# A change to a kernel

A Trainium2 kernel in raw Bass. Each change is traced through the code before it is run; then its result is given, and at the end why.

## The inputs

From the reference program:

~~~python
D_MODEL = 1024
BATCH = 1
SEQ = 512
DEPTH = 2
GRID_W = 64
CTX_LEN = 256
CHUNK = GRID_W
N_EVEN = (DEPTH + 1) // 2
N_ODD = DEPTH // 2
EPS = 1e-6
GDN_HEADS = 4
GDN_DK = 128
GDN_DV = 128
GDN_QK = GDN_HEADS * GDN_DK
GDN_V = GDN_HEADS * GDN_DV
SHORT_CONV = 3
GLA_HEADS = 4
GLA_DK = 64
GLA_DV = 128
GLA_QK = GLA_HEADS * GLA_DK
GLA_V = GLA_HEADS * GLA_DV
GLA_GATE_RANK = 16
GLA_GATE_TAU = 16.0
AB_SIZES = (GDN_QK, GDN_QK, GDN_V, GDN_V, 2 * GDN_HEADS, 2 * GDN_HEADS, GLA_QK, GLA_QK, GLA_V, GLA_V, 2 * GLA_GATE_RANK)
AB_SPLITS = tuple(sum(AB_SIZES[: i + 1]) for i in range(len(AB_SIZES) - 1))
AB_WIDTH = sum(AB_SIZES)
MIX_WIDTH = GDN_V + GLA_V
HY_ORDER = 2
HY_SHORT = 3
HY_EMB = 33
HY_BANDS = (HY_EMB - 1) // 2
HY_HIDDEN = 64
HY_MIN_DECAY = math.log(1e-2) / 1.5
HY_MAX_DECAY = math.log(1e-2) / 0.3
HY_SHIFT = 0.05
D_FF = -(-8 * D_MODEL // (3 * 256)) * 256
D_FF_2 = 2816
FFN_RES_SCALE = 0.5
RMS_EPS = 1e-6
PLE_DIM = 256
QBLK = 128
A_HEADS = 8
B_HEADS = 8
def setup_inputs(seed=0):
    out = dict(first_inputs(seed))
    for name, value in second_inputs(seed + 1).items():
        if name != "x":
            out[name + "_2"] = value
    return out
def setup_inputs(seed=0):
    import zlib
    import numpy as np
    out = dict(_drawn_inputs(seed))
    spreads = {}
    factors = {'c_ctx': 3.422,
     'norm1_w': 6.455,
     'norm2_w': 6.483,
     'gdn_norm_w': 8.0,
     'gla_gate_b': 8.0,
     'gla_norm_w': 8.0,
     'hy_pos_b1': 3.112,
     'hy_freq': 8.0,
     'ple_norm_2': 200.0,
     'ev_sinks_2': 18.161,
     'ev_cq_norm_2': 8.0,
     'ev_ckv_norm_2': 6.489,
     'ffb_norm_2': 8.0,
     'od_b_f_2': 22.44,
     'od_w_in_2': 5.12,
     'od_w_out_2': 5.211}
    for name, (base, spread) in spreads.items():
        noise = np.random.default_rng([zlib.crc32(name.encode()), seed]).standard_normal(out[name].shape)
        drawn = base * np.exp(spread * noise) if base else spread * noise
        out[name] = jnp.asarray(drawn.astype(out[name].dtype))
    for name, factor in factors.items():
        out[name] = (out[name] * factor).astype(out[name].dtype)
    return out
~~~

## The kernel

This version passes the check below. Parts that the changes do not touch are left out, as marked.

~~~python
import math
import numpy as np
import concourse.bass as bass
from concourse import mybir
from concourse.alu_op_type import AluOpType as ALU
F32 = mybir.dt.float32
F32R = mybir.dt.float32r
I32 = mybir.dt.int32
ACT = mybir.ActivationFunctionType
AX = mybir.AxisListType
D = 1024
L = 512
# ... lines 13 to 17 left out
K = 1024
BASE = 16512
R0 = 82 * K
# ... lines 21 to 43 left out
    def put(self, name, *keys, n=1):
        s = self.sem(name)
        self.count[name] += n
        self.newest = (name, self.count[name])
        for key in keys:
            assert key not in self.value, key
            self.value[key] = self.newest
        return s, n
# ... lines 52 to 54 left out
    def at(self, key):
        if key in self.value:
            name, v = self.value[key]
        elif self.known:
            name, v = self.known[key]
        else:
            name, v = "unknown", 1
        return self.sem(name), v
    def now(self):
        name, v = self.newest
        return self.sems[name], v
# ... lines 66 to 68 left out
        self.held, self.turn, self.bank = {}, {}, {}
# ... lines 70 to 73 left out
        before = self.held.get(i)
        self.held[i] = group
        assert group not in self.bank, group
        self.bank[group] = i
        return self.psum[i], before
    def of(self, group):
        return self.psum[self.bank[group] if group in self.bank else self.known.get(group, 0)]
# ... lines 81 to 88 left out
    def add(self, key, name, lead, r0, nk, c0, ncols, split=True):
        c = Chunk(len(self.list), len(self.split) if split else None, (name, lead), r0, nk, c0, ncols)
        self.list.append(c)
        if split:
            self.split.append(c)
        assert key not in self.by, key
        self.by[key] = c
# ... lines 96 to 113 left out
        ("a1", "ffa_w_gate_up_2", "ffa_w_gate_up_2", FF, "ffa_w_down_2", (1,)),
        ("b1", "ffb_w_gate_up_2", "ffb_w_gate_up_2", FF, "ffb_w_down_2", (1,)))
LATE = {"n5": ("ffa", 0), "n7": ("ffb", 0), "n8": ("ple", 0), "n9": ("ffa", 1), "n11": ("ffb", 1), "n12": ("ple", 1),
        "n6": ("mix", 0), "n10": ("mix", 1)}
EARLY = ("n1", "n2", "n3", "n13")
# ... lines 119 to 124 stand in the diff
    def mod(upto):
        x = done[0]
        if x < upto:
            i, cc = MODS[x]
            W.add(("mod", x), "mod_w", (i,), 0, 8, cc * 256, 256, False)
            done[0] += 1
    def lin(st, name, kt, c0, ncols, upto=0):
        for cc in range(0, ncols, 256):
# ... lines 133 to 135 left out
    def ffn(i):
        st, wg, wu, uoff, wd, lead = FFNS[i]
        for part, c0, nch in FFN_PARTS:
# ... lines 139 to 141 left out
            for cc in range(4):
                if (st[0], part, cc) == ("b", 1, 2):
                    W.add(("pu" + st[1], 0), "ple_w_proj_2", lead, 0, 2, 0, D, False)
                if (st, part, cc) == ("a1", 1, 2):
# ... lines 146 to 152 stand in the diff
    mod(MODS_PROJ)
    mod(MODS_PROJ)
    W.bar()
    lin("z0", "ab_w_in", 8, 1536, 512)
# ... lines 157 to 179 left out
        for cc in range(4):
            W.add(("pg%d" % li, cc), "ple_w_gate_2", (li,), 0, 8, cc * 256, 256)
    return W
class Kern:
    def __init__(self, nc, I, out, known_events, known_banks):
        self.nc, self.I, self.out = nc, I, out
        self.ev = Events(nc, known_events)
        self.psum = [nc.alloc_psum_tensor(f"ps{i}", [128, 512], F32) for i in range(8)]
        self.bk = Banks(self.psum, known_banks)
        self.W = weights_in_order()
        self.named = {}
        sb = self.sb
        self.pk = sb("pk", [128, PKW], 0)
        self.ident = sb("ident", [128, 128], 4 * K)
        self.ones = sb("ones", [128, 128], 4 * K + 512)
        self.onesD = sb("onesD", [128, 128], 5 * K)
        self.cols = sb("cols", [128, 512], 5 * K + 512)
# ... lines 197 to 200 left out
        self.rstd = sb("rstd", [128, L], 80 * K)
        self.sq = [sb(f"sq{i}", [128, 512], R0 + (118 + 2 * i) * K) for i in range(3)]
        self.X = self.two("X", 0)
        self.X2 = self.two("X2", 82 * K)
        self.X7 = self.two("X7", 0, 8, LT)
# ... lines 206 to 208 left out
        self.eps = self.cols[:, 446:447]
        self.eps2 = self.cols[:, 447:448]
        self.gain5 = self.cols[:, 448:456]
        self.root5 = self.cols[:, 456:464]
        self.rcol = self.cols[:, 465:469]
        self.spare = self.cols[:, 469:470]
        cols = self.cols
        self.cs = cols[:, 0:16].rearrange("p (k w) -> p k w", w=2)
        self.mv = [cols[:, 16 + 96 * i:112 + 96 * i].rearrange("p (m w) -> p m w", w=2) for i in range(2)]
    def sb(self, name, shape, off, dt=F32):
        n = self.named[name] = self.named.get(name, -1) + 1
        return self.nc.alloc_sbuf_tensor_at(f"{name}_{n}" if n else name, shape, dt, offset=BASE + off)
# ... lines 221 to 223 left out
    def col(self, name, i=0, n=1, rows=128):
        o = PK[name][0]
        return self.pk[0:rows, o + i:o + i + n]
# ... lines 227 to 244 left out
    def A(self, i, j):
        base = 208 + 32 * i + 8 * j
        return lambda m: self.cols[:, base + m:base + m + 1]
    def M(self, i, j, w=0):
        return lambda m: self.mv[i][:, 8 * j + m, w:w + 1]
    def wcol(self, name, i):
        return lambda m: self.col(name, i * 8 + m)
def room(k, pe, group, among=ALL7):
    ps, before = k.bk.take(group, among)
    if before is not None:
        pe.wait_ge(*k.ev.at(("out",) + before))
    return ps
# ... lines 257 to 272 left out
def split_lo(k, dve, n):
    c = k.W.split[n]
    dve.wait_ge(*k.ev.at(("hi", n)))
    dve.tensor_tensor(k.part(k.wlo, c), k.raw(c), k.part(k.whi, c).bitcast(F32), ALU.subtract).then_inc(
# ... lines 277 to 286 left out
def quarter_lo(k, dve, n, q):
    c = k.W.split[n]
    dve.wait_ge(*k.ev.at(("hi quarter", n, q)))
    dve.tensor_tensor(quarter(k.part(k.wlo, c), q), quarter(k.raw(c), q), quarter(k.part(k.whi, c), q).bitcast(F32),
                      ALU.subtract).then_inc(*k.ev.put("dve_wlo", *([("lo", n), ("raw free", c.j)] if q == 3 else [])))
# ... lines 292 to 303 left out
def tr(k, pe, o, a):
    n = a.shape[0]
    return pe.transpose(o, a, k.ident[0:n, 0:n])
# ... lines 307 to 316 left out
    for st, m, key, s, M, ends in blocks:
# ... lines 318 to 320 left out
    for kk in range(kt):
        for x in xkeys(kk):
            pe.wait_ge(*k.ev.at(x))
        for st, m, key, s, M, ends in blocks:
# ... lines 325 to 334 left out
        for m, key, s, M, ends in blocks[:together] if after is not None else ():
            after(m, ends)
    for m, key, s, M, ends in blocks[together:]:
# ... lines 338 to 342 left out
        for t0, n in widths:
# ... lines 344 to 376 left out
def square_act(k, act, tag, i, src, n=L, made=None):
# ... lines 378 to 380 left out
    act.activation(k.sq[i % 3][0:src.shape[0], 0:n], src, ACT.Square).then_inc(*k.ev.put("act_sq", ("sq", tag, i)))
def sum_pe(k, pe, tag, i, last, ps, lhs, n=L):
    pe.wait_ge(*k.ev.at(("sq", tag, i)))
    pe.matmul(ps[:, 0:n], lhs[:, :], k.sq[i % 3][:, 0:n], start=i == 0, stop=i == last).then_inc(
        *k.ev.put("pe_sum", ("summed", tag, i)))
def std_act(k, act, tag, last, ps, dst, n=L):
    act.wait_ge(*k.ev.at(("summed", tag, last)))
    act.activation(dst, ps[:, 0:n], ACT.Sqrt, bias=k.eps2 if tag == "n5" else k.eps).then_inc(*k.ev.put("act_std", ("std", tag), ("out", "sum", tag)))
def rstd_dve(k, dve, tag, dst):
    dve.wait_ge(*k.ev.at(("std", tag)))
    dve.reciprocal(dst, dst).then_inc(*k.ev.put("dve_rstd", ("rstd", tag)))
def apply_act(k, act, tag, nk, n, B, X, x0=0, between=None):
    for i in range(nk):
        if between is not None:
            between(i)
        act.wait_ge(*k.ev.at(("xt", tag, i)))
        hi, src = X[0][:, i, x0:x0 + n], k.sq[i % 3][:, 0:n]
        if B is None:
            act.activation(hi, src, ACT.Copy).then_inc(*k.ev.put("act_x", ("xhi", tag, i)))
        else:
            act.activation(hi, src, ACT.Identity, bias=B(i)).then_inc(*k.ev.put("act_x", ("xhi", tag, i)))
def apply_dve(k, dve, tag, src, nk, n, rs, A, B, X, x0=0, between=None):
    def low(i):
        hi, lo, xt = X[0][:, i, x0:x0 + n].bitcast(F32), X[1][:, i, x0:x0 + n], k.sq[i % 3][:, 0:n]
        dve.wait_ge(*k.ev.at(("xhi", tag, i)))
        if B is None:
            dve.tensor_tensor(lo, xt, hi, ALU.subtract).then_inc(*k.ev.put("dve_x", ("x", tag, i)))
        else:
            dve.scalar_tensor_tensor(lo, xt, B(i), hi, ALU.add, ALU.subtract).then_inc(*k.ev.put("dve_x", ("x", tag, i)))
    for i in range(nk):
        if between is not None:
            between(i)
        if i == 0:
            dve.wait_ge(*k.ev.at(("rstd", tag)))
        elif i >= 3:
            dve.wait_ge(*k.ev.at(("x", tag, i - 3)))
        dve.scalar_tensor_tensor(k.sq[i % 3][:, 0:n], src(i), A(i), rs, ALU.mult, ALU.mult).then_inc(
            *k.ev.put("dve_xt", ("xt", tag, i), *rs_done(k, tag, i == nk - 1)))
        if i > 0:
            low(i - 1)
    low(nk - 1)
def early_sq_act(k, act, tag, m):
# ... lines 423 to 425 left out
    act.activation(k.sq[m % 2][:, :], k.h[:, m, :], ACT.Square).then_inc(*k.ev.put("act_sq", ("sq", tag, m)))
def early_pool(k, pool, tag):
    acc = k.sq[2][:, :]
    for m in range(1, pool_squares(tag)):
        pool.wait_ge(*k.ev.at(("sq", tag, m)))
        if m > 1:
            pool.wait_ge(*k.ev.at(("sqsum", tag, m - 1)))
        pool.tensor_tensor(acc, k.sq[0][:, :] if m == 1 else acc, k.sq[m % 2][:, :], ALU.add).then_inc(
# ... lines 434 to 440 left out
        ps = k.bk.of(("busy", tag))
    else:
        ps = room(k, pe, ("busy", tag))
# ... lines 444 to 446 left out
        ins = pe.matmul(ps[:, :], w[:, 0:128], w[:, 0:512], start=True, stop=True)
# ... lines 448 to 450 left out
    ps, n = k.psum[NB], pool_squares(tag)
# ... lines 452 to 460 left out
def spread_pe(k, pe, tag):
    if tag in NEXT_CHUNK:
        keep_busy_pe(k, pe, tag, 2, False)
    ps = room(k, pe, ("rs", tag))
    pe.wait_ge(*k.ev.at(("rcol", tag)))
    for t in range(4):
        ins = pe.matmul(ps[:, t * 128:t * 128 + 128], k.rcol[:, t:t + 1].to_broadcast([128, 128]), k.ident[:, :], start=True,
                        stop=True)
    ins.then_inc(*k.ev.put("pe_sum", ("rstd", tag)))
# ... lines 470 to 472 left out
    ps = k.psum[NB]
    pe.wait_ge(*k.ev.at(("sqsum", tag, 7)))
    for t in range(4):
        ins = pe.matmul(ps[:, t:t + 1], k.sq[2][:, t * 128:t * 128 + 128], k.onesD[:, 0:1], start=t == 0, stop=t == 3)
    ins.then_inc(*k.ev.put("pe_sum", ("summed", tag, 7)))
def late_rs_act(k, act, tag):
    act.wait_ge(*k.ev.at(("rstd", tag)))
    act.activation(k.rstd[:, :], k.bk.of(("rs", tag))[:, :], ACT.Copy).then_inc(
        *k.ev.put("act_std", ("rs copy", tag), ("out", "rs", tag)))
def h_norm_act(k, act, tag):
    if tag in COMPACT:
        act.wait_ge(*k.ev.at(("summed", tag, 7)))
        act.activation(k.rcol, k.psum[NB][:, 0:4], ACT.Sqrt, bias=k.eps).then_inc(*k.ev.put("act_std", ("std", tag)))
# ... lines 486 to 497 left out
def h_apply_act(k, act, tag, B, between=None):
    apply_act(k, act, tag, 8, L, B, k.X, between=between)
def h_apply_dve(k, dve, tag, A, B, between=None):
# ... lines 501 to 512 left out
def gained_act(k, act, tag, m):
    act.wait_ge(*k.ev.at(("h", tag, m)))
    act.activation(gained_x(k, tag)[0][:, m, :], k.h[:, m, :], ACT.Copy, scale=late_gain(k, tag, m)).then_inc(
# ... lines 516 to 518 left out
    act.activation(k.sq[m % 2][:, :], k.h[:, m, :], ACT.Square, scale=k.root5[:, m:m + 1] if tag == "n5" else 1.0).then_inc(
        *k.ev.put("act_sq", ("sq", tag, m)))
def gained_dve(k, dve, tag, m):
    X = gained_x(k, tag)
    dve.wait_ge(*k.ev.at(("xhi", tag, m)))
    dve.scalar_tensor_tensor(X[1][:, m, :], k.h[:, m, :], late_gain(k, tag, m), X[0][:, m, :].bitcast(F32), ALU.mult,
                             ALU.subtract).then_inc(*k.ev.put("dve_x", ("x", tag, m)))
def gained_pool(k, pool, tag):
    acc = k.sq[2][:, :]
    for m in range(1, 8):
        pool.wait_ge(*k.ev.at(("sq", tag, m)))
        if m > 1:
            pool.wait_ge(*k.ev.at(("sqsum", tag, m - 1)))
        pool.tensor_tensor(acc, k.sq[0][:, :] if m == 1 else acc, k.sq[m % 2][:, :], ALU.add).then_inc(
            *k.ev.put("pool_sq", ("sqsum", tag, m)))
def gained_sum_pe(k, pe, tag):
    pe.wait_ge(*k.ev.at(("sqsum", tag, 7)))
    pe.matmul(k.psum[NB][:, :], k.onesD[:, :], k.sq[2][:, :], start=True, stop=True).then_inc(
        *k.ev.put("pe_sum", ("summed", tag, 7)))
def own_norm_pool(k, pool):
    ev, tmp, acc = k.ev, k.sq[0][:, :], k.sq[1][:, :]
# ... lines 540 to 547 left out
def own_norm_pe(k, pe):
    pe.wait_ge(*k.ev.at(("std", "n5")))
    pe.wait_ge(*k.ev.at(("own sum", 7)))
    pe.matmul(k.psum[NB][:, :], k.onesD[:, :], k.sq[1][:, :], start=True, stop=True).then_inc(
        *k.ev.put("pe_sum", ("summed", "n4", 7)))
def own_norm_dve(k, dve, c):
    if c == 2:
        rstd_dve(k, dve, "n4", k.sq[0][:, :])
    for i in {3: (0, 1, 2), 4: (3, 4, 5), 5: (6, 7)}.get(c, ()):
        if i == 0:
            dve.wait_ge(*k.ev.at(("rstd", "n4")))
        dve.scalar_tensor_tensor(k.h[:, i, :], k.h[:, i, :], k.col("fin1", i), k.sq[0][:, :], ALU.mult, ALU.mult).then_inc(
            *k.ev.put("dve_h"))
def scaled_residual_dve(k, dve, group, tag, m, gate, ps, tmp):
    dve.wait_ge(*k.ev.at(("mm",) + group))
    dve.wait_ge(*k.ev.now())
    dve.tensor_tensor(tmp, ps[:, :], k.rstd[:, :], ALU.mult).then_inc(*k.ev.put("dve_h", ("out",) + group))
# ... lines 565 to 567 left out
def outlin_pe(k, pe, st, tag, X, xkeys, step=None, first=0, stops=()):
    def after(m, ends):
        if step is not None and m in stops:
            step()
    lin_pe(k, pe, st, keys_of(st, D), 8, X, xkeys, after=after, first=first)
    if tag in EARLY:
        early_pe(k, pe, tag)
def root_table(k, act):
    act.activation(k.spare, k.eps, ACT.Sqrt)
def outlin_act(k, act, st, tag):
    for m, key, s, M, ends in groups(k, keys_of(st, D)):
# ... lines 579 to 589 left out
def outlin_dve(k, dve, st, tag, gate, step=None):
    for m, key, s, M, ends in groups(k, keys_of(st, D)):
        last = m == 5 and step is not None
# ... lines 593 to 599 left out
        if m == 7 and step is not None:
# ... lines 601 to 604 left out
            next_lo(k, dve, key)
        if ends and m < 7 and step is not None:
            step()
def start_mem(k):
    k.ctxT = k.sb("ctxT", [128, 8, LC], R0 + 64 * K)
# ... lines 610 to 616 stand in the diff
    for j in range(NR):
        load_chunk(k, sp, j)
    sp.dma_start(k.h[:, :, :], k.I["xT"].rearrange("(k p) t -> p k t", p=128)).then_inc(
        *ev.put("d_x", ("in", "x"), n=16))
    sp.dma_start(k.ident[:, :], k.I["ident"]).then_inc(*ev.put("d_ident", ("in", "ident"), n=16))
    for j in range(NR, 9):
        load_chunk(k, sp, j)
    sp.dma_start(k.ctxT[:, :, :], k.I["ctxT"].rearrange("(k p) t -> p k t", p=128)).then_inc(
        *ev.put("d_ctx", ("in", "ctx"), n=16))
# ... lines 626 to 650 stand in the diff
    pe.wait_ge(*k.ev.at(("squares", "nc")))
    for t in range(2):
        ins = pe.matmul(ps[:, t:t + 1], k.sqc[:, 0, t * 128:t * 128 + 128], k.onesD[:, 0:1], start=True, stop=True)
    ins.then_inc(*k.ev.put("pe_sum", ("summed", "nc", 7)))
def ctx_spread_pe(k, pe):
    ps = room(k, pe, ("rs", "nc"), (5,))
    pe.wait_ge(*k.ev.at(("rcol", "nc")))
    for t in range(2):
        ins = pe.matmul(ps[:, t * 128:t * 128 + 128], k.rcol[:, t:t + 1].to_broadcast([128, 128]), k.ident[:, :], start=True,
                        stop=True)
    ins.then_inc(*k.ev.put("pe_sum", ("rstd", "nc")))
def start_act(k, act):
# ... lines 663 to 686 stand in the diff
    apply_act(k, act, "nc", 8, LC, k.M(0, 0, 1), k.X7, L)
def khalf(x, g):
    return x.rearrange("p (g c) -> p g c", g=2)[:, g, :]
def split_half_hi(k, act, g):
    c = k.W.split[0]
    act.wait_ge(*k.ev.at(("raw", c.j)))
    act.activation(khalf(k.part(k.whi, c), g), khalf(k.raw(c), g), ACT.Copy).then_inc(
        *k.ev.put("act_whi", ("hi half", g)))
def split_half_lo(k, dve, g):
    c = k.W.split[0]
# ... lines 697 to 734 stand in the diff
    dve.memset(k.eps2, EPS * EPS)
    dve.memset(k.ones[:, :], 1.0)
    dve.memset(k.onesD[:, :], 1.0 / D).then_inc(*ev.put("dve_const", "consts"))
    for a in k.pad:
# ... lines 739 to 741 left out
    dve.memset(k.cols[:, 430:445], 0.0).then_inc(*ev.put("dve_proj"))
    dve.wait_ge(*ev.now())
    dve.memset(k.cols[:, 437:438], 1.0).then_inc(*ev.put("dve_proj", "e8"))
    dve.wait_ge(*ev.at(("in", "pk")))
    dve.tensor_tensor(k.gain5, k.col("fin1", 0, 8), k.col("ffa", 0, 8), ALU.mult)
    dve.tensor_tensor(k.root5, k.col("fin1", 0, 8), k.col("fin1", 0, 8), ALU.mult).then_inc(*ev.put("dve_mod", "gain5"))
    def mod_out(cc):
# ... lines 749 to 786 stand in the diff
    k.macc1 = k.sb("macc", [128, 256], R0 + 112 * K)
    k.mslot = [k.sb("mslot", [128, 8, 256], R0 + (88 + 8 * i) * K) for i in range(3)]
def macc_of(k, x):
    return k.macc_proj[max(0, x + 4 - MODS_PROJ)] if x < MODS_PROJ else k.macc1
# ... lines 791 to 798 left out
    i, cc = MODS[x]
    src = k.I["mod_w"][i][:, cc * 256:cc * 256 + 256].rearrange("(k p) c -> p k c", p=128)
    sp.dma_start(k.mslot[x % 3][:, :, :], src).then_inc(*k.ev.put(f"d_mod{x % 3}", ("mod raw", x), n=16))
def mod_fin_pe(k, pe, x):
    ps = room(k, pe, ("modf", x), AB5 if x < 6 else ALL7)
    pe.wait_ge(*k.ev.at(("macc", x)))
    for s in range(2):
        ins = pe.matmul(ps[:, s:s + 1], macc_of(k, x)[:, s * 128:s * 128 + 128], k.ones[:, 0:1], start=True, stop=True)
    ins.then_inc(*k.ev.put("pe_mod", ("mm", "modf", x)))
def mod_fin_dve(k, dve, x):
    i, cc = MODS[x]
    dve.wait_ge(*k.ev.at(("mm", "modf", x)))
    dve.tensor_tensor(k.mv[i][:, 2 * cc:2 * cc + 2, 0], k.bk.of(("modf", x))[:, 0:2], k.col("modb", 48 * i + 2 * cc, 2),
                      ALU.add).then_inc(*k.ev.put("dve_mod", ("out", "modf", x)))
# ... lines 813 to 823 left out
def mod_sum_dve(k, dve, x):
    (raw, there), acc = mod_slot(k, x), macc_of(k, x)[:, :]
    dve.wait_ge(*k.ev.at(there))
    dve.tensor_scalar(acc, raw[:, 0, :], k.cs[:, 0, 0:1], None, ALU.mult).then_inc(*k.ev.put("dve_mod"))
    for kk in range(1, 8):
        dve.wait_ge(*k.ev.now())
        ins = dve.scalar_tensor_tensor(acc, raw[:, kk, :], k.cs[:, kk, 0:1], acc, ALU.mult, ALU.add)
        ins.then_inc(*k.ev.put("dve_mod", *([("macc", x)] if kk == 7 else [])))
    if x < MODS_PROJ:
        k.ev.also(("raw free", k.W[("mod", x)].j))
def mod_gain(k, dve, i, j, x):
    name, sc = (("n1", 8), ("n1", 8), ("n2", 32))[j]
    base = 208 + 32 * i + 8 * j
    dve.wait_ge(*k.ev.at(("out", "modf", x)))
    dve.scalar_tensor_tensor(k.cols[:, base:base + 8], k.mv[i][:, sc:sc + 8, 0], 1.0, k.col(name, 8 * i, 8), ALU.add,
                             ALU.mult).then_inc(*k.ev.put("dve_mod", ("A", i, j)))
class Steps:
    def __init__(self, step, lo, hi, end=None, first=True):
        self.step, self.x, self.lo, self.hi, self.end, self.first = step, lo, lo, hi, end, first
# ... lines 843 to 874 left out
def late_pe(k, pe, m):
    buf = k.pad[m % 2]
    if m < 8:
        for d0, c0, n in qk_parts(m):
            pe.wait_ge(*k.ev.at(("sqn", m, d0)))
            ps = k.psum[5 if d0 == 0 else 6]
            ins = pe.matmul(ps[0:8, 0:n], k.cols[:, 437 - m:445 - m], buf[:, d0:d0 + n],
                            start=m == 0 or (d0 > 0 and m == 4), stop=m == 7)
        ins.then_inc(*k.ev.put("pe_late", ("late", m)))
    else:
        for t0, c0, n in V_PARTS:
            ps = room(k, pe, ("vt", m, t0), AB5)
            pe.wait_ge(*k.ev.at(("silu", m)))
            for j in range(n):
                ins = tr(k, pe, ps[:, j * 128:j * 128 + 128], buf[:, c0 + j * 128:c0 + j * 128 + 128])
            ins.then_inc(*k.ev.put("pe_late", ("mm", "vt", m, t0), *([("late", m)] if t0 else [])))
def scale_pe(k, pe, m):
    for t0, n in ((0, L), (L, LC))[0:1 if m < 4 else 2]:
        ps = room(k, pe, ("qkn", m, t0), AB5)
# ... lines 894 to 896 left out
        pe.matmul(ps[:, 0:n], k.ident[0:8, m:m + 1].to_broadcast([8, 128]), k.ss[:, t0:t0 + n], start=True,
# ... lines 898 to 900 left out
    for t0, n in ((0, L), (L, LC))[0:1 if m < 4 else 2]:
# ... lines 902 to 905 left out
def proj_pe(k, pe):
# ... lines 907 to 923 left out
    for t0, n in W2:
        for m in range(2):
            room(k, pe, ("qkv", m, t0), AB5)
        if t0:
            ctx_spread_pe(k, pe)
# ... lines 929 to 934 stand in the diff
            for m in range(2):
                o = slice(m * 128, m * 128 + 128)
                ins = mm3(pe, k.bk.of(("qkv", m, t0))[:, 0:n], wh[:, kk, o], wl[:, kk, o], k.X7[0][:, kk, t0:t0 + n],
                          k.X7[1][:, kk, t0:t0 + n], kk == 0, kk == 7)
# ... lines 939 to 941 left out
    lin_pe(k, pe, "qkv", keys_of("qkv", 1536), 8, k.X7, lambda kk: (), W2, AB5, after, first=2)
# ... lines 943 to 947 left out
    lin_pe(k, pe, "glx", keys_of("glx", 64), 8, k.X7, lambda kk: (), W2, after=side)
    late_pe(k, pe, 11)
    lin_pe(k, pe, "lq", keys_of("lq", 256), 8, k.X7, lambda kk: (), after=side)
    gates_pe(k, pe)
    la_pe(k, pe, 0)
    lin_pe(k, pe, "lk", keys_of("lk", 256), 8, k.X7, lambda kk: (), W2, after=side)
# ... lines 954 to 960 left out
    lintok_pe(k, pe, "lv", keys_of("lv", 512), 8, k.X7, 6, after=behind)
    k.ev.also(("end", "proj", "pe"))
LA_TILES = ((4, 5, 0), (3, 1, 2))
def gates_pe(k, pe):
    ev = k.ev
    ps = room(k, pe, ("gab cols",))
    for t0, n in W2:
        pe.wait_ge(*ev.at(("out", "glx", 0, t0)))
    for t in range(6):
        ins = tr(k, pe, ps[:, t * 16:t * 16 + 16], k.gab[:, tok(t)])
    ins.then_inc(*ev.put("pe_prep", ("mm", "gab cols")))
# ... lines 972 to 975 left out
        ps = room(k, pe, ("la", t))
# ... lines 977 to 981 left out
    ps = room(k, pe, ("cc",))[:, 0:96].rearrange("p (f d t h) -> p f d t h", f=2, d=2, t=6)
# ... lines 983 to 986 left out
def gates_exp_act(k, act):
    ev = k.ev
# ... lines 989 to 991 left out
    act.activation(k.bx[:, :, :], pv[:, :, 8:16], ACT.Exp, scale=-1.0).then_inc(*ev.put("act_prep", "bx0", ("out", "gab cols")))
    act.wait_ge(*ev.at("gx1"))
    act.activation(k.spl, k.spl, ACT.Exp, scale=-1.0).then_inc(*ev.put("act_prep", "spl exp"))
def gates_ln_act(k, act):
    act.wait_ge(*k.ev.at("spl exp"))
    act.activation(k.spl, k.spl, ACT.Ln, bias=1.0).then_inc(*k.ev.put("act_prep", "gx2"))
def la_exp_act(k, act, b):
    for i, t in enumerate(LA_TILES[b]):
        act.wait_ge(*k.ev.at(("la abs", t)))
        act.activation(k.lae[i][:, :], k.lae[i][:, :], ACT.Exp, scale=-1.0).then_inc(*k.ev.put("act_prep", ("la exp", t)))
def la_ln_act(k, act, b):
    for i, t in enumerate(LA_TILES[b]):
        act.wait_ge(*k.ev.at(("la exp", t)))
        act.activation(k.lae[i][:, :], k.lae[i][:, :], ACT.Ln, bias=1.0).then_inc(*k.ev.put("act_prep", ("la ln", t)))
def cc_act(k, act):
    act.wait_ge(*k.ev.at(("mm", "cc")))
    ps = k.bk.of(("cc",))[:, 0:96].rearrange("p (f d t h) -> p f d t h", f=2, d=2, t=6)
# ... lines 1009 to 1012 left out
def gates_abs_dve(k, dve):
    ev = k.ev
    dve.wait_ge(*ev.at(("mm", "gab cols")))
# ... lines 1016 to 1023 left out
    ev = k.ev
# ... lines 1025 to 1043 left out
def la_dve(k, dve, b):
    for i, t in enumerate(LA_TILES[b]):
        dve.wait_ge(*k.ev.at(("la ln", t)))
        dve.scalar_tensor_tensor(k.lax[i][:, :], k.lax[i][:, :], 0.0, k.lae[i][:, :], ALU.min, ALU.subtract).then_inc(
# ... lines 1048 to 1051 left out
        ins = dve.tensor_tensor(k.cc[:, 4, d], k.cc[:, 2, d], k.bx[:, :, 4 * d:4 * d + 4], ALU.mult)
# ... lines 1053 to 1067 left out
def proj_act(k, act):
    ev = k.ev
    for m, key, s, M, ends in groups(k, keys_of("qkv", 1536)):
# ... lines 1071 to 1077 left out
        for t0, n in W2:
# ... lines 1079 to 1086 left out
        if m < 8:
# ... lines 1088 to 1092 left out
            for d0, c0, n in qk_parts(m):
                act.wait_ge(*ev.at(("silu", m)))
                act.activation(buf[:, d0:d0 + n], dst[:, d0:d0 + n], ACT.Square).then_inc(
# ... lines 1096 to 1098 left out
        if m == 8:
            for t0, n in ((0, L), (L, LC)):
                act.wait_ge(*ev.at(("ss+", t0)))
                act.activation(k.ss[:, t0:t0 + n], k.ss[:, t0:t0 + n], ACT.Sqrt).then_inc(
# ... lines 1103 to 1106 left out
        for m, key, s, M, ends in groups(k, keys_of(st, n)):
# ... lines 1108 to 1130 left out
    for t0, c0, n in V_PARTS:
# ... lines 1132 to 1140 left out
def plain_act(k, act, st, m, M):
    for t0, n in plain_widths(st):
        act.wait_ge(*k.ev.at(("mm", st, m, t0)))
        act.activation(plain_of(k, st, m, M)[:, t0:t0 + n], k.bk.of((st, m, t0))[0:M, 0:n], ACT.Copy, scale=plain_scale(st)).then_inc(
            *k.ev.put("act_proj", ("out", st, m, t0)))
def plain_dve(k, dve, st, m, M):
    for t0, n in plain_widths(st):
        dve.wait_ge(*k.ev.at(("mm", st, m, t0)))
        dve.tensor_scalar(plain_of(k, st, m, M)[:, t0:t0 + n], k.bk.of((st, m, t0))[0:M, 0:n], plain_scale(st), None, ALU.mult).then_inc(
            *k.ev.put("dve_proj", ("out", st, m, t0)))
def glx_dve(k, dve):
    for t0, n in W2:
# ... lines 1153 to 1156 left out
    ev, buf = k.ev, k.pad[m % 2]
# ... lines 1158 to 1172 left out
    ev = k.ev
# ... lines 1174 to 1181 left out
    for m, key, s, M, ends in groups(k, keys_of("qkv", 1536)):
# ... lines 1183 to 1208 left out
        for m, key, s, M, ends in groups(k, keys_of(st, n)):
# ... lines 1210 to 1311 left out
    k.cc = k.sb("cc", [128, 5, 2, 6, 4], R0 + 107 * K)
# ... lines 1313 to 1349 left out
    ev = k.ev
# ... lines 1351 to 1359 left out
    ev, put, t = k.ev, k.ev.put, TTS[d][j]
# ... lines 1361 to 1370 left out
        ps = bank("eR")
# ... lines 1372 to 1374 left out
        ps = bank("kk")
        both(ps, lambda hh: k.kT[:, h0 + hh, tok(t)], lambda hh: k.kT[:, h0 + hh, tok(t)]).then_inc(*put(sig, ("mm", "kk") + me))
    elif s == "at":
        ps = bank("at")
        both(ps, lambda hh: k.kT[:, h0 + hh, tok(t)], lambda hh: k.qT[:, h0 + hh, tok(t)]).then_inc(*put(sig, ("mm", "at") + me))
    elif s == "NT":
        ps = bank("NT")
# ... lines 1382 to 1386 left out
        ps = bank("BT")
        pe.wait_ge(*ev.at(("BT",) + me))
        pe.wait_ge(*ev.at(("X",) + me))
        ins = both(ps, lambda hh: k.BT[:, d, h0 + hh], lambda hh: X[:, hh])
# ... lines 1391 to 1396 left out
        ps = bank("X")
# ... lines 1398 to 1402 left out
        ps = bank("kt")
# ... lines 1404 to 1407 left out
        ps = bank("u0")
# ... lines 1409 to 1413 left out
        ps = bank("u")
# ... lines 1415 to 1423 left out
        ps = bank("S")
# ... lines 1425 to 1427 left out
        ps = bank("o")
# ... lines 1429 to 1439 left out
    ev, put = k.ev, k.ev.put
# ... lines 1441 to 1448 left out
        ps = room(k, pe, ("bc", j), RING6)
# ... lines 1450 to 1455 left out
        ps = room(k, pe, ("kd", j), RING6)
# ... lines 1457 to 1473 left out
        ps = room(k, pe, ("kv", j, c, d), KV)
# ... lines 1475 to 1484 left out
        ps = room(k, pe, ("lo", j, d), RING6)
# ... lines 1486 to 1499 left out
    ev = k.ev
# ... lines 1501 to 1509 left out
def gdn_step_act(k, act, d, hp, j, s, part):
    ev, put, t = k.ev, k.ev.put, TTS[d][j]
# ... lines 1512 to 1528 left out
    elif s == "E":
        act.wait_ge(*ev.at(("eR",) + me))
        act.activation(k.N_[:, d, hs], k.N_[:, d, hs], ACT.Exp, scale=-1.0).then_inc(*put(sig, ("NE",) + me))
        if j >= 2:
            act.activation(k.atg[:, d, hs], k.atg[:, d, hs], ACT.Exp, scale=-1.0).then_inc(*put(sig, ("aE",) + me))
# ... lines 1534 to 1549 left out
def gla_step_act(k, act, j, s):
    ev, put = k.ev, k.ev.put
# ... lines 1552 to 1555 left out
    elif s == "lbc":
# ... lines 1557 to 1559 left out
        act.activation(k.bcs[:, :], k.bk.of(("bc", j))[:, :], ACT.Copy, scale=1.0 / 16.0).then_inc(*put("act_gla", ("bcs", j), ("out", "bc", j)))
    elif s == "lkd":
# ... lines 1562 to 1564 left out
        act.activation(k.kdt[:, :], k.bk.of(("kd", j))[:, :], ACT.Exp, scale=1.0 / 16.0).then_inc(*put("act_gla", ("kdx", j), ("out", "kd", j)))
# ... lines 1566 to 1571 left out
    elif s == "ldf":
# ... lines 1573 to 1576 left out
        act.activation(k.ek[:, :], k.dif[:, :], ACT.Exp, scale=-1.0).then_inc(*put("act_gla", ("ek", j)))
def gdn_dve(k, dve):
    ev = k.ev
# ... lines 1580 to 1593 left out
def gdn_step_dve(k, dve, d, hp, j, s, part, made):
    ev, put, t = k.ev, k.ev.put, TTS[d][j]
# ... lines 1596 to 1607 left out
            ins = dve.scalar_tensor_tensor(k.N_[:, d, h0 + hh], ps("kk")[:, hh * 128:hh * 128 + 128], bd[:, hh:hh + 1],
                                           k.N_[:, d, h0 + hh], ALU.mult, ALU.mult)
# ... lines 1610 to 1613 left out
        dve.tensor_tensor(k.atg[:, d, hs], b2(ps("at")[:, :]), k.atg[:, d, hs], ALU.mult).then_inc(
            *put(sig, ("at",) + me, ("out", "at") + me))
    elif s == "Xn":
        dve.wait_ge(*mm("X"))
        o = XX[:, 0 if part < 4 else 1]
        dve.tensor_tensor(o, o, b2(ps("X")), ALU.subtract).then_inc(
# ... lines 1620 to 1626 left out
    elif s == "u":
# ... lines 1628 to 1633 left out
        dve.tensor_tensor(k.ub[d][hp][part][rs], k.UK[d][hp][rs, 0], b2(ps("u")[rs, :]), ALU.subtract).then_inc(
# ... lines 1635 to 1640 left out
                                           ps("S")[:, hh * 128:hh * 128 + 128], ALU.mult, ALU.add)
# ... lines 1642 to 1650 left out
    ev, put = k.ev, k.ev.put
# ... lines 1652 to 1705 left out
        ps = k.bk.of(("kv", j, c, d))
# ... lines 1707 to 1711 left out
    ev = k.ev
# ... lines 1713 to 1722 left out
    put = k.ev.put
# ... lines 1724 to 1733 left out
def gdn_step_pool(k, pool, d, hp, j, s, part):
    ev, put, t = k.ev, k.ev.put, TTS[d][j]
# ... lines 1736 to 1748 left out
    elif s == "X":
# ... lines 1750 to 1752 left out
        pool.tensor_tensor(X, X, over2(k.ident[:, :]), ALU.add).then_inc(*put(sig, ("X", d, hp, j, 0)))
# ... lines 1754 to 1773 left out
        for m, key, s, M, ends in groups(k, keys_of(st, 512)):
# ... lines 1775 to 1789 left out
    ps = room(k, pe, ("busy", name))
    for i in range(n):
        ins = pe.matmul(ps[:, :], k.ident[:, :], k.h[:, i, :], start=True, stop=True)
# ... lines 1793 to 1797 left out
    for kk in range(8):
# ... lines 1799 to 1808 left out
    ev = k.ev
    ends_of(k, pe, "gdn", ("act", "dve", "pool"))
    ps = room(k, pe, ("sum", "hn"))
# ... lines 1812 to 1844 left out
def ab_act(k, act):
    ev = k.ev
# ... lines 1847 to 1852 left out
    def between(i):
        if i == 0:
            square(0)
            square(1)
        elif i < 3:
            square(i + 1)
        elif i < 5:
            z0_half_act(k, act, i - 3)
# ... lines 1861 to 1881 left out
def ab_dve(k, dve):
    ev = k.ev
# ... lines 1884 to 1887 left out
    def between(i):
        if i in (4, 6):
            z0_half_dve(k, dve, i // 2 - 2)
# ... lines 1891 to 1895 left out
    def low(y):
        dve.wait_ge(*ev.at(("yhi", y)))
        dve.tensor_tensor(k.Y[1][:, y, :], k.gtmp[y % 4][:, :], k.Y[0][:, y, :].bitcast(F32), ALU.subtract).then_inc(
            *ev.put("dve_gate", ("y", y)))
# ... lines 1900 to 1920 left out
def ffn_pe(k, pe, i, norm, tag, step=None):
    st, ev = FFNS[i][0], k.ev
# ... lines 1923 to 2755 left out
def even_act(k, act):
# ... lines 2757 to 2777 left out
    for x, i, _, i2, i3 in w_turns():
        if i is not None:
# ... lines 2780 to 2783 left out
            for e in range(2):
                ins = act.activation(k.wE[:, i % 3, e, 256 - n:257], k.wP[:, i % 4, e, 256 - n:257], ACT.Exp,
                                     bias=wx(k, i, 2)[:, e:e + 1], accum_out=wx(k, i, 4)[:, e:e + 1])
# ... lines 2787 to 3103 left out
def odd_act(k, act):
# ... lines 3105 to 3113 left out
    for st, dst, scale in (("fq", k.qs, 0.125), ("fk", k.ks, 1.0)):
        for m in range(8):
# ... lines 3116 to 3120 left out
            if (st, m) == ("fq", 5):
                act.wait_ge(*ev.at(("mm", "negc")))
                act.activation(k.negc[:, :, :], k.bk.of(("negc",))[:, 0:64].rearrange("p (t h) -> p t h", t=4), ACT.Copy,
                               scale=-1.0).then_inc(*ev.put("act_odd", "negc", ("out", "negc")))
# ... lines 3125 to 3129 left out
    for i in range(4):
        for t in range(4):
# ... lines 3132 to 3134 left out
            act.activation(k.fv[t][:, 2 * i:2 * i + 2, :].rearrange("p n (b c) -> p n b c", b=3)[:, :, 0:3:2, :],
                           k.bk.of(("fv", i, t))[:, 0:256].rearrange("p (n b c) -> p n b c", n=2, b=2), ACT.Copy,
                           scale=k.rcol[:, t:t + 1]).then_inc(*ev.put("act_odd", ("out", "fv", i, t)))
    next_hi(k, act, ("fv", 768))
    for i, (p, kb) in enumerate(FOX2):
        for e in range(2):
# ... lines 3141 to 3144 left out
            act.activation(k.fpt[(2 * i + e) % 8][:, 0:n], k.bk.of(("p2", p, kb, e))[:, 0:n], ACT.Exp,
                           bias=k.negc[:, kb, hh:hh + 1]).then_inc(*ev.put("act_odd", ("fpt", i, e), ("out", "p2", p, kb, e)))
# ... lines 3147 to 3606 left out
def col(a):
    a = np.asarray(a)
    a = a.reshape(-1, 128)
    return a.T
# ... lines 3611 to 3613 left out
    def put(name, a, rows=128):
        o, n = PK[name]
        pk[0:rows, o:o + n] = a
# ... lines 3617 to 3685 left out
~~~

## The check

Each version is built for the chip and then run in the instruction-level simulator with its race detector on. The run must end, and the outputs must be finite and agree with the reference within bounds. A version can fail by a data race, a semaphore race, a deadlock, NaN or inf, wrong values, a read of memory that it has not written, or a refusal by the build. The simulator fills memory that was never written with NaN and refuses most reads of bytes that still belong to an earlier tile.

## Change 1, to the kernel above

~~~diff
--- before.py
+++ after.py
@@ -119,6 +119,8 @@
 COMPACT = EARLY + ("n6", "n10")
 FFN_PARTS = ((0, 0, 6), (1, 6, 5))
 EV_PARTS = (("cq", 768, 256), ("ckv", 1024, 128), ("krx", 0, 128), ("ak", 512, 128), ("aq", 0, 512), ("av", 640, 128))
+START_ORDER = (0, 4, 1, 5, 2, 6, 3, 7)
+START_BANKS, START_COLS = (3, 4, 5, 6), (2,)
 def weights_in_order():
     W = Weights()
     done = [0]
@@ -146,7 +148,7 @@
                     W.add(("fl", 0), "od_w_in_2", (0,), 0, 8, 3072, 16, False)
                 for q in range(2):
                     W.add((st, "d", part, cc, q), wd, lead, (c0 * 2 + q * nch) * 128, nch, cc * 256, 256)
-    for cc in range(8):
+    for cc in START_ORDER:
         W.add(("mod0", cc), "mod_w", (0,), 0, 8, cc * 256, 256, False)
     for st, c0, ncols in AB_PARTS:
         lin(st, "glx" if st == "glx" else "ab_w_in", 8, c0, ncols, MODS_PROJ)
@@ -610,7 +612,6 @@
     k.mrow = k.sb("mrow", [2, 2048], R0 + 72 * K)
     k.sqx = k.sb("sqx", [128, 8, L], R0 + 48 * K)
     k.sqc = k.sb("sqc", [128, 8, LC], R0 + 84 * K)
-    k.xr = k.sb("xr", [128, 8, L], R0 + 92 * K)
 def start_sp(k, sp):
     ev = k.ev
     sp.dma_start(k.pk[:, :], k.I["pk"]).then_inc(*ev.put("d_pk", ("in", "pk"), n=16))
@@ -626,25 +627,32 @@
 def start_pe(k, pe):
     ev = k.ev
     pe.wait_ge(*ev.at("cs"))
-    for cc in range(8):
+    for n, cc in enumerate(START_ORDER):
         c = k.W[("mod0", cc)]
-        ps = room(k, pe, ("mod0", cc))
+        ps = room(k, pe, ("mod0", cc), START_BANKS)
+        if n == 4:
+            room(k, pe, ("mod0 cols",), START_COLS)
         pe.wait_ge(*ev.at(("raw", c.j)))
         for kk in range(8):
+            if (n, kk) == (4, 3):
+                pe.wait_ge(*ev.at(("in", "ident")))
+                start_cols_pe(k, pe, 0)
+                start_cols_pe(k, pe, 1)
+            if (n, kk) == (6, 3):
+                start_cols_pe(k, pe, 2)
             ins = pe.matmul(ps[0:2, 0:256], k.cs[:, kk, :], k.raw3(c)[:, kk, :], start=kk == 0, stop=kk == 7)
         ins.then_inc(*ev.put("pe_mod", ("mm", "mod0", cc), ("raw free", c.j)))
-        if cc == 4:
+        if n == 3:
             pe.wait_ge(*ev.at(("squares", "n0")))
             pe.matmul(k.psum[NB][:, :], k.onesD[:, :], k.sqx[:, 0, :], start=True, stop=True).then_inc(
                 *ev.put("pe_sum", ("summed", "n0", 7)))
-    ps = room(k, pe, ("mod0 cols",))
-    o = ps[:, 0:32].rearrange("p (m w) -> p m w", w=2)
-    pe.wait_ge(*ev.at(("in", "ident")))
-    for m in range(16):
-        if m % 2 == 0:
-            pe.wait_ge(*ev.at(("out", "mod0", m // 2)))
-        ins = tr(k, pe, o[:, m, :], k.mrow[0:2, m * 128:m * 128 + 128])
-    ins.then_inc(*ev.put("pe_mod", ("mm", "mod0 cols")))
+def start_cols_pe(k, pe, a):
+    o = k.bk.of(("mod0 cols",))[:, 0:32].rearrange("p (m w) -> p m w", w=2)
+    for cc in (a, 4 + a):
+        pe.wait_ge(*k.ev.at(("out", "mod0", cc)))
+        for m in (2 * cc, 2 * cc + 1):
+            ins = tr(k, pe, o[:, m, :], k.mrow[0:2, m * 128:m * 128 + 128])
+    ins.then_inc(*k.ev.put("pe_mod", ("mm", "mod0 cols", a)))
 def ctx_norm_pe(k, pe):
     ps = k.psum[NB]
     pe.wait_ge(*k.ev.at(("std", "n0")))
@@ -663,24 +671,24 @@
     ev = k.ev
     act.wait_ge(*ev.at(("in", "pk")))
     act.activation(k.cols[:, 0:16], k.col("cc", 0, 16), ACT.Silu).then_inc(*ev.put("act_cs", "cs"))
+    act.wait_ge(*ev.at("consts"))
+    act.wait_ge(*ev.at("gain5"))
+    act.activation(k.root5, k.root5, ACT.Sqrt, bias=k.eps).then_inc(*ev.put("act_cs", "root5"))
     act.wait_ge(*ev.at(("in", "x")))
     for i in range(2):
         act.activation(k.sqx[:, 4 * i:4 * i + 4, :], k.h[:, 4 * i:4 * i + 4, :], ACT.Square).then_inc(
             *ev.put("act_sq", ("sq", "n0", i)))
-    act.wait_ge(*ev.at("consts"))
     std_act(k, act, "n0", 7, k.psum[NB], k.rstd[:, :])
-    act.wait_ge(*ev.at("gain5"))
-    act.activation(k.root5, k.root5, ACT.Sqrt, bias=k.eps).then_inc(*ev.put("act_cs", "root5"))
-    for g in range(2):
-        split_half_hi(k, act, g)
-    for i in range(4):
-        start_hi(k, act, i)
-    act.wait_ge(*ev.at(("in", "ctx")))
-    for g in range(2):
-        act.activation(k.sqc[:, 4 * g:4 * g + 4, :], k.ctxT[:, 4 * g:4 * g + 4, :], ACT.Square).then_inc(
-            *ev.put("act_sq", ("sq", "nc", g)))
-    for i in range(4, 8):
-        start_hi(k, act, i)
+    def between(i):
+        if i == 5:
+            for g in range(2):
+                split_half_hi(k, act, g)
+        if i == 6:
+            act.wait_ge(*ev.at(("in", "ctx")))
+            for g in range(2):
+                act.activation(k.sqc[:, 4 * g:4 * g + 4, :], k.ctxT[:, 4 * g:4 * g + 4, :], ACT.Square).then_inc(
+                    *ev.put("act_sq", ("sq", "nc", g)))
+    apply_act(k, act, "n0", 8, L, k.M(0, 0), k.X7, between=between)
     split_hi(k, act, 1)
     act.wait_ge(*ev.at(("summed", "nc", 7)))
     act.activation(k.rcol[:, 0:2], k.psum[NB][:, 0:2], ACT.Sqrt, bias=k.eps).then_inc(*ev.put("act_std", ("std", "nc")))
@@ -697,38 +705,25 @@
     dve.wait_ge(*k.ev.at(("hi half", g)))
     dve.tensor_tensor(khalf(k.part(k.wlo, c), g), khalf(k.raw(c), g), khalf(k.part(k.whi, c), g).bitcast(F32),
                       ALU.subtract).then_inc(*k.ev.put("dve_wlo", ("lo half", g), *([("lo", 0), ("raw free", c.j)] if g else [])))
-def start_hi(k, act, i):
-    if i == 0:
-        act.wait_ge(*k.ev.at(("A", 0, 1)))
-    act.wait_ge(*k.ev.at(("xr", "n0", i // 2)))
-    act.activation(k.X7[0][:, i, 0:L], k.xr[:, i, :], ACT.Identity, bias=k.M(0, 0)(i), scale=k.A(0, 0)(i)).then_inc(
-        *k.ev.put("act_x", ("xhi", "n0", i)))
-def start_lo(k, dve):
-    def ctx_add(n):
-        if n == 4:
-            dve.wait_ge(*k.ev.at(("sq", "nc", 1)))
-        if 0 < n < 4:
+def ctx_add(k, dve):
+    dve.wait_ge(*k.ev.at(("sq", "nc", 1)))
+    for n in (4, 2, 1):
+        if n < 4:
             dve.wait_ge(*k.ev.at(("ctx added", 2 * n)))
-        if n:
-            dve.tensor_tensor(k.sqc[:, 0:n, :], k.sqc[:, 0:n, :], k.sqc[:, n:2 * n, :], ALU.add).then_inc(
-                *k.ev.put("dve_sq", ("ctx added", n), *([("squares", "nc")] if n == 1 else [])))
-    def low(i):
-        dve.wait_ge(*k.ev.at(("xhi", "n0", i)))
-        dve.wait_ge(*k.ev.at(("xt", "n0", i)))
-        dve.tensor_tensor(k.X7[1][:, i, 0:L], k.sq[i % 3][:, :], k.X7[0][:, i, 0:L].bitcast(F32), ALU.subtract).then_inc(
-            *k.ev.put("dve_x", ("x", "n0", i)))
-    for i in range(8):
-        if i >= 3:
-            dve.wait_ge(*k.ev.at(("x", "n0", i - 3)))
-        dve.tensor_scalar(k.sq[i % 3][:, :], k.xr[:, i, :], k.A(0, 0)(i), k.M(0, 0)(i), ALU.mult, ALU.add).then_inc(
-            *k.ev.put("dve_xt", ("xt", "n0", i)))
-        if i > 0:
-            low(i - 1)
-        if i == 2:
-            split_half_lo(k, dve, 1)
-        if i >= 4:
-            ctx_add(8 >> (i - 3))
-    low(7)
+        dve.tensor_tensor(k.sqc[:, 0:n, :], k.sqc[:, 0:n, :], k.sqc[:, n:2 * n, :], ALU.add).then_inc(
+            *k.ev.put("dve_sq", ("ctx added", n), *([("squares", "nc")] if n == 1 else [])))
+def start_cols_dve(k, dve, a):
+    ev = k.ev
+    dve.wait_ge(*ev.at(("mm", "mod0 cols", a)))
+    o = k.bk.of(("mod0 cols",))[:, 0:32].rearrange("p (m w) -> p m w", w=2)
+    for m in (2 * a, 8 + 2 * a):
+        dve.tensor_tensor(k.mv[0][:, m:m + 2, :], o[:, m:m + 2, :], k.col("modb", m, 2).unsqueeze(2).to_broadcast([128, 2, 2]),
+                          ALU.add).then_inc(*ev.put("dve_mod", *([("out", "mod0 cols")] if m == 14 else [])))
+    dve.wait_ge(*ev.now())
+    for w in range(2):
+        o = 208 + 8 * w + 2 * a
+        dve.scalar_tensor_tensor(k.cols[:, o:o + 2], k.mv[0][:, 8 + 2 * a:10 + 2 * a, w], 1.0, k.col("n1", 2 * a, 2), ALU.add,
+                                 ALU.mult).then_inc(*ev.put("dve_mod", ("A", 0, w, a)))
 def start_dve(k, dve):
     ev = k.ev
     dve.memset(k.eps, EPS)
@@ -749,38 +744,43 @@
         dve.wait_ge(*ev.at(("mm", "mod0", cc)))
         dve.tensor_copy(k.mrow[0:2, cc * 256:cc * 256 + 256], k.bk.of(("mod0", cc))[0:2, 0:256]).then_inc(
             *ev.put("dve_mod", ("out", "mod0", cc)))
-    for cc in range(3):
-        mod_out(cc)
-    dve.wait_ge(*ev.at(("sq", "n0", 1)))
-    for n in (4, 2, 1):
-        dve.tensor_tensor(k.sqx[:, 0:n, :], k.sqx[:, 0:n, :], k.sqx[:, n:2 * n, :], ALU.add).then_inc(
-            *ev.put("dve_sq", *([("squares", "n0")] if n == 1 else [])))
+    for n in range(3):
+        mod_out(START_ORDER[n])
+    def add(o, n, step):
+        dve.tensor_tensor(k.sqx[:, o:o + n, :], k.sqx[:, o:o + n, :], k.sqx[:, o + step:o + step + n, :], ALU.add).then_inc(
+            *ev.put("dve_sq", *([("squares", "n0")] if step == 4 else [])))
         dve.wait_ge(*ev.now())
-    mod_out(3)
+    for g in range(2):
+        dve.wait_ge(*ev.at(("sq", "n0", g)))
+        add(4 * g, 2, 2)
+        add(4 * g, 1, 1)
+    add(0, 1, 4)
+    mod_out(START_ORDER[3])
     rstd_dve(k, dve, "n0", k.rstd[:, :])
-    mod_out(4)
-    dve.wait_ge(*ev.at(("rstd", "n0")))
-    for i in range(4):
-        dve.tensor_tensor(k.xr[:, 2 * i:2 * i + 2, :], k.h[:, 2 * i:2 * i + 2, :],
-                          k.rstd[:, :].unsqueeze(1).to_broadcast([128, 2, L]), ALU.mult).then_inc(
-            *ev.put("dve_sq", ("xr", "n0", i)))
-    for cc in (5, 6, 7):
-        mod_out(cc)
-    dve.wait_ge(*ev.at(("mm", "mod0 cols")))
-    o = k.bk.of(("mod0 cols",))[:, 0:32].rearrange("p (m w) -> p m w", w=2)
-    dve.tensor_tensor(k.mv[0][:, 0:16, :], o, k.col("modb", 0, 16).unsqueeze(2).to_broadcast([128, 16, 2]),
-                      ALU.add).then_inc(*ev.put("dve_mod", ("out", "mod0 cols")))
-    dve.wait_ge(*ev.now())
-    for w in range(2):
-        dve.scalar_tensor_tensor(k.cols[:, 208 + 8 * w:216 + 8 * w], k.mv[0][:, 8:16, w], 1.0, k.col("n1", 0, 8), ALU.add,
-                                 ALU.mult).then_inc(*ev.put("dve_mod", ("A", 0, w)))
-    split_half_lo(k, dve, 0)
-    dve.wait_ge(*ev.at(("A", 0, 1)))
-    start_lo(k, dve)
+    mod_out(START_ORDER[4])
+    start_cols_dve(k, dve, 0)
+    start_cols_dve(k, dve, 1)
+    def between(i):
+        if i == 2:
+            mod_out(START_ORDER[5])
+        if i == 4:
+            mod_out(START_ORDER[6])
+            start_cols_dve(k, dve, 2)
+        if i == 5:
+            split_half_lo(k, dve, 0)
+            mod_out(START_ORDER[7])
+        if i == 6:
+            split_half_lo(k, dve, 1)
+            start_cols_dve(k, dve, 3)
+        if i % 2 == 0:
+            dve.wait_ge(*ev.at(("A", 0, 0, i // 2)))
+    apply_dve(k, dve, "n0", lambda i: k.h[:, i, :], 8, L, k.rstd[:, :], k.A(0, 0), k.M(0, 0), k.X7, between=between)
+    ctx_add(k, dve)
     split_lo(k, dve, 1)
     dve.wait_ge(*ev.at(("std", "nc")))
     dve.reciprocal(k.rcol[:, 0:2], k.rcol[:, 0:2]).then_inc(*ev.put("dve_rstd", ("rcol", "nc")))
     dve.wait_ge(*ev.at(("x", "n0", 7)))
+    dve.wait_ge(*ev.at(("A", 0, 1, 3)))
     apply_dve(k, dve, "nc", lambda i: k.ctxT[:, i, :], 8, LC, k.bk.of(("rs", "nc"))[:, 0:LC], k.A(0, 1), k.M(0, 0, 1), k.X7, L)
 def mod_mem(k):
     k.macc_proj = [k.sb("macc", [128, 256], o) for o in (R0 + 124 * K, R0 + 122 * K + 512, R0 + 124 * K, R0 + 114 * K)]
@@ -929,6 +929,8 @@
         for kk in range(8):
             if (t0, kk) == (0, 7):
                 ctx_norm_pe(k, pe)
+            if (t0, kk) == (0, 2):
+                start_cols_pe(k, pe, 3)
             pe.wait_ge(*k.ev.at(("x", "n0" if t0 == 0 else "nc", kk)))
             if (t0, kk) == (0, 4):
                 pe.wait_ge(*k.ev.at(("lo", c.n)))
~~~

### Trace

**Step 1. Hunks in order.**
- Constants: `START_ORDER` = (0,4,1,5,2,6,3,7), banks (3,4,5,6) for mod0 and bank 2 for its columns.
- `weights_in_order`: the eight mod0 chunks enter the list in that order.
- Memory: `xr` is dropped (R0+92K, 16 KiB).
- `start_pe`: order n=0..7, fixed banks, column transposes split over a=0..3 and placed inside open matmul groups; the n0 sum moves to after n=3.
- `start_act`: root5 moves up; `apply_act` for n0 replaces `start_hi`; the half splits go in at i=5 and the ctx squares at i=6.
- DVE helpers: `start_lo` goes, `ctx_add` stands alone, and `start_cols_dve` is new with keys `("A",0,w,a)`.
- `start_dve`: new sum tree, new interleaving through `between`.
- `proj_pe`: `start_cols_pe(k, pe, 3)` at (0,2).

**Step 2. Mod0 banks.** Four banks in turn give n=0..3 banks 3,4,5,6 and n=4..7 the same again. Is a bank overwritten before its copy? `room` waits on `("out",) + before`: n=4 waits for out of cc 0, n=5 for cc 4, n=6 for cc 1, n=7 for cc 5. DVE produces cc 0,4,1 first, then cc 5 after the squares tree. No overwrite is possible.

**Step 3. Squares tree.** g=0: wait `("sq","n0",0)`, then sqx[0:2] += [2:4] and sqx[0] += [1]. g=1: sqx[4:6] += [6:8], sqx[4] += [5]. Last, `add(0, 1, 4)` gives sqx[0] += sqx[4], all eight planes. Each add is followed by `dve.wait_ge(*ev.now())`. ACT's second square writes planes 4..7 while DVE works on 0..3, which are disjoint. `squares` is put only for step == 4, so once. PE waits for it after n=3; DVE needs only mm of n=0..2 before producing it, so there is no cycle.

**Step 4. Transposes a=0 and a=1.** At (4,3) PE waits on ident, then out of cc 0,4 and cc 1,5. cc 5 is START_ORDER[3]; its copy needs mm of n=3, already issued, and precedes `rstd_dve`. The open group lies in bank 3 while the transposes go to bank 2, so clearing written bits there leaves the group alone. Each transpose sits in its own columns and accumulates nothing; an earlier pair's data survives, because the Trainium skill's PSUM page says a start clears bits, not data.

**Step 5. Can DVE read bank 2 while PE writes it?** That would be a bank collision, so each pair needs an order.
- `start_cols_dve(0)` waits for cols 0 only, and PE could be writing cols 1. Before it DVE executes `mod_out(START_ORDER[4])`, waiting on mm of cc 2, which is n=4. That matmul comes after both transpose groups in PE order, and matmuls complete in order. Closed.
- PE's cols 2 at (6,3) waits on out of cc 2 and cc 6. The copy of cc 6 sits in `between(2)`, after `start_cols_dve` 0 and 1 on the strict FIFO DVE queue. Closed.
- PE's cols 3 waits on out of cc 7, in `between(5)`, after `start_cols_dve(2)` in `between(4)`. Closed.
- The later owner of bank 2 must wait for `("out","mod0 cols")`, put at m == 14, the last PSUM read of a=3.

**Step 6. Deadlock walk.** DVE i=2 waits mm cc 6 (n=5); PE n=5 needs only out of cc 4. DVE i=4 waits mm cc 3 (n=6), whose middle needs out of cc 6, given at i=2. DVE i=5 waits on `hi half` 0: ACT makes it after xhi 4, and xt 4 is already issued. Then mm cc 7 (n=7) needs out of cc 5, done. DVE i=6 waits `hi half` 1, then cols 3, which PE issues at proj (0,2). PE gets there with x 0 and x 1, made by `low(0)` and `low(1)`, and a low half probably waited on in omitted lines; `("lo half",0)` comes at i=5. Cols 3 needs cc 3 and cc 7, out at i=4 and i=5. It stands before the x wait of kk=2. The (0,4) wait on `("lo", c.n)` is met at i=6, before `start_cols_dve(3)`. No cycle.

**Step 7. Does t0=0 of qkv take bank 2?** Then room would wait for an event that needs PE itself. AB5's definition and `take`'s turn rule are omitted. The direct use of psum[5] and psum[6] by `late_pe` and bank (5,) for the ctx spread suggest 0..4, with the first two turns 0 and 1 and the second pass 2 and 3. Lines 907 to 923 are left out. The printed lines show no failure here.

**Step 8. Context norm.** At (0,7) PE waits on `("squares","nc")`, which `ctx_add` now makes after `low(7)`. ACT's ctx squares at i=6 precede xhi 6, so `("sq","nc",1)` arrives without PE's work in `proj_pe`. Inside, n=4 then n=2 waits `("ctx added",4)` and n=1 waits `("ctx added",2)`; planes 8→4→2→1. Bank 5, for `ctx_spread_pe`, was held by cc 3, out at i=4.

**Step 9. Modulation values.** a=0 writes mv 0,1 and 8,9; a=3 writes 6,7 and 14,15, so the four cover 0..15. `wait_ge(*ev.now())` follows the second write, on the same `dve_mod` counter as the first. Gains land at 208+8w+2a, matching `A(0,0)` and `A(0,1)`. Before i=0,2,4,6 the wait on `("A",0,0,i // 2)` covers two columns each. ACT's bias from mv is reached through `("xt","n0",i)`, which DVE issues after that wait. For ctx, `("A",0,1,3)` is the last gain write. Each tensor_tensor has one PSUM input and an SBUF broadcast, which is legal.

**Step 10. Temporaries.** xt(i) goes to sq[i % 3] after the x(i-3) wait, and x(i-3) itself followed xhi(i-3). `low(i)` waits xhi(i), later than xt(i). The nc pass still starts behind `("x","n0",7)`. The product h·A·rstd plus bias is the same formula, with `lo` computed as xt + B − hi. `rstd` and `h` are now read until xt 7; `("rstd","n0")` is waited on at i=0, and no printed line rewrites either so early.

**Step 11. Moved root5 and removed keys.** `consts` and `gain5` are waited for before the root; DVE reaches both with no ACT event. `std_act` follows, so eps is written. `("A",0,0)`, `("A",0,1)`, `("mm","mod0 cols")` and `("xr",…)` vanish; every printed reader of them is removed too. Omitted readers cannot be judged. Dropping xr only frees bytes.

**Step 12. Weighing.** No fault was found. The riskiest new access is the split use of bank 2 by PE transposes and DVE reads, closed by `pe.wait_ge(*k.ev.at(("out", "mod0", cc)))` together with where the `mod_out` calls stand. What remains is the unseen rotation of AB5. The forecast is that the version passes.

Verdict before the run: it passes the check (chance of passing: 86 in 100).

### Result

The version failed with a data race.

~~~text
PsumBankConflict: PSUM bank conflict (core 0): PE WRITE(ps2) and the earlier DVE READ(ps2) both use PSUM bank 2, partitions 0-31, and nothing orders them: the earlier instruction is DVE instruction #31 and engine PE is only synchronized with DVE instructions through #25.
Prior Instruction I-21811 : DVE TensorTensor out=[dt.float32@cols_53_set+36:[[512, 128], [1, 4]]] in=[dt.float32@ps2_set+20:[[512, 128], [1, 4]], dt.float32@pk_49_set+26:[[894, 128], [1, 2], [0, 2]]] op=AluOpType.add  update:S[dve_mod]++1
Current Instruction I-1179 :  PE Matmult wait:S[dve_mod]>=6 out=[dt.float32@ps2_set+8:[[512, 128], [1, 2]]] in=[dt.float32@ident_50_set:[[128, 2], [1, 2]], dt.float32@mrow_79_set+512:[[2048, 2], [1, 128]]] start_tensor_calc=True stop_tensor_calc=True is_transpose=True tile_size=(32, 128) tile_position=(0, 0) 
~~~

## Trying a fix

The message names `ps2` columns from 8, which is m = 4: the first transpose of `start_cols_pe(k, pe, 2)`. DVE #31 reads columns from 20, m = 10: the second add of `start_cols_dve(k, dve, 1)`. Step 5 credits PE with waiting for cc 6, but the new loop `for cc in (a, 4 + a):` waits and writes pair by pair, so m = 4 and 5 go out after cc 2 alone. In `dve_mod`, gain5 is 1 and the first five copies are 2 to 6, so `>=6` is the copy of cc 2, which precedes both DVE column steps. The same slip stands at a = 3: cc 3 is copied in `between(4)` before `start_cols_dve(k, dve, 2)`. The repair brings the wait on 4 + a before the first transpose. Its copy follows every earlier column read, and also the copy of cc a on the same counter; one place in the helper mends both calls.

~~~diff
--- before.py
+++ after.py
@@ -649,6 +649,6 @@
 def start_cols_pe(k, pe, a):
     o = k.bk.of(("mod0 cols",))[:, 0:32].rearrange("p (m w) -> p m w", w=2)
+    pe.wait_ge(*k.ev.at(("out", "mod0", 4 + a)))
     for cc in (a, 4 + a):
-        pe.wait_ge(*k.ev.at(("out", "mod0", cc)))
         for m in (2 * cc, 2 * cc + 1):
             ins = tr(k, pe, o[:, m, :], k.mrow[0:2, m * 128:m * 128 + 128])
~~~

For a = 2 the wait becomes 15: six, four increments from each of two column steps, then the copy of cc 6. That covers #31. For a = 3 the copy of cc 7 covers the reads of a = 2. No new dependency arises, since each call already held this wait before its signal; it only moves two transposes later. Counts and space stay. The remaining risk is a second fault behind this one, such as the unseen AB5 rotation. Chance of passing: 87 in 100.

The patched version passed the check.

The run confirms that waiting on `4 + a` first closes the reported race and builds without a deadlock; the patched version was not run on a chip. It cures the fault. It gives up starting the first pair of transposes of each group before the second chunk is copied, which a = 0 and 1 did not need. For a = 3 the slip is in the helper, but no run tested that call alone, so its exposure is not proven.

## Why change 1 failed

The Trainium skill's PSUM page gives the rule: TensorE writing and VectorE reading one bank and quadrant at the same time raises a collision, disjoint columns included, and the read can return wrong data. Before the change all sixteen transposes stood in front of one signal, and DVE read only after it. A chip is harmed whenever the two overlap; how often they do was not run.

The trace in hindsight. Step 5 asked the right question and closed it wrongly: "PE's cols 2 at (6,3) waits on out of cc 2 and cc 6." That treats both waits as standing before the whole group. Listing the waits before the first transpose would have shown that one of them stood behind two writes.

The next bullet reasons in the same faulty way. The cc 7 wait comes only after m = 6 and 7, so it does not protect them. Whether they are exposed is not shown: if the omitted lines of `proj_pe` wait for `("lo half", 0)` before kk = 0, as step 6 supposes, that event is made in `between(5)`, behind the reads of `start_cols_dve(k, dve, 2)`, and gives the order. The patched version makes it explicit for a = 3.

The first bullet, on cols 0 against cols 1, holds. Step 12 named the right access but cited the wait that, where it stood, did not close it.

To carry over. When one engine's writes to a quadrant of a PSUM bank are split into groups interleaved with another engine's reads of it, order every write against every read, one way or the other. Either the read waits for the write, or for a compute instruction or a drain that follows it on the same engine, as the reads of cols 0 do for the writes of cols 1, or a wait that stands before the write is for the read, or for a compute instruction or a drain that follows it on the same engine. A wait later in the group's loop protects only the writes behind it.
